# A change to a kernel

A Trainium2 kernel in raw Bass. Each change is traced through the code before it is run; then its result is given, and at the end why.

## The inputs

From the reference program:

~~~python
D_MODEL = 1024
BATCH = 1
SEQ = 256
DEPTH = 2
DEC_BATCH = 8
DEC_SEQ = 8
PAST_LEN = 1024
PAGE_SIZE = 128
N_A = DEPTH // 2
N_B = DEPTH - N_A
HEAD_DIM = 64
H_A = D_MODEL // HEAD_DIM
H_B = D_MODEL // HEAD_DIM
D_FF = ((8 * D_MODEL // 3 + 255) // 256) * 256
LORA_W = 64
LORA_A = 64
LORA_V = 32
LORA_G = 128
ATTN_BLOCK = 128
RMS_EPS = 1e-6
LNX_EPS = 64e-5
kernel_name = 'rwkv7_fox_yoco_macaron_step'
~~~

The reference program's inputs, by name, type and shape:

~~~text
x_prompt: float32 [1, 256, 1024]
x_sample: float32 [8, 8, 1024]
cache_k: float32 [80, 128, 16, 64]
cache_v: float32 [80, 128, 16, 64]
cache_logf: float32 [80, 128, 16]
state_wkv: float32 [1, 8, 16, 64, 64]
state_shift: float32 [1, 8, 1024]
page_table: int32 [8, 8]
ffn_norm: float32 [2, 2, 1024]
ffn_w_in: float32 [2, 2, 1024, 5632]
ffn_w_out: float32 [2, 2, 2816, 1024]
mix_norm: float32 [2, 1024]
rw_mu: float32 [1, 6, 1024]
rw_w_rkv: float32 [1, 3, 1024, 1024]
rw_w0: float32 [1, 1024]
rw_w1: float32 [1, 1024, 64]
rw_w2: float32 [1, 64, 1024]
rw_a0: float32 [1, 1024]
rw_a1: float32 [1, 1024, 64]
rw_a2: float32 [1, 64, 1024]
rw_v0: float32 [0, 1024]
rw_v1: float32 [0, 1024, 32]
rw_v2: float32 [0, 32, 1024]
rw_g1: float32 [1, 1024, 128]
rw_g2: float32 [1, 128, 1024]
rw_k_k: float32 [1, 1024]
rw_k_a: float32 [1, 1024]
rw_r_k: float32 [1, 16, 64]
rw_lnx_w: float32 [1, 1024]
rw_lnx_b: float32 [1, 1024]
rw_w_o: float32 [1, 1024, 1024]
kv_norm: float32 [1024]
w_kv: float32 [1024, 2048]
k_norm: float32 [64]
w_f: float32 [1024, 16]
b_f: float32 [16]
fox_w_q: float32 [1, 1024, 1024]
fox_q_norm: float32 [1, 64]
fox_w_o: float32 [1, 1024, 1024]
~~~

## The kernel

This version passes the check below. Parts that the changes do not touch are left out, as marked.

~~~python
from contextlib import ExitStack
import numpy as np
import concourse.bass as bass
from concourse import mybir
P = 128
D = 1024
DT = D // P
TP, BS, TS = 256, 8, 64
T = TP + TS
QS = TS // BS
H, HD = 16, 64
HP = H // 2
FF = 2816
FT = FF // P
PAST, PAGE = 1024, 128
PAGES = PAST // PAGE
C = 64
# ... lines 18 to 20 left out
SLOTS = 4
# ... lines 22 to 28 left out
AX = mybir.AxisListType
# ... lines 30 to 33 left out
    first, owner = {}, []
    def add(name, n, who="d"):
        first[name] = len(owner)
# ... lines 37 to 143 left out
    def take(slot, pieces=1):
# ... lines 145 to 148 left out
        for slot in slots:
# ... lines 150 to 173 left out
def const_arrays():
# ... lines 175 to 206 left out
    part, hd = i % C // H, i % H
# ... lines 208 to 223 left out
def build(nc, A, O):
    first, owner = plan_tiles()
# ... lines 226 to 243 left out
    with ExitStack() as ctx:
# ... lines 245 to 247 left out
        def S(name):
            if name not in sems:
                sems[name] = ctx.enter_context(nc.semaphore(name))
            return sems[name]
        TW = DT * T
        h_f = sb("h", [P, TW])
        with nc.sbuf_tensor("xn", [P, TW], F32) as xn_f, nc.sbuf_tensor("ring", [P, 3, 2 * SLAB], F32) as ring, \
                nc.sbuf_tensor("arena", [P, 11 * TW], F32) as arena, nc.sbuf_tensor("extra", [P, 2048], F32) as extra:
# ... lines 256 to 263 left out
        s_pr = [sb("root", [P, 3 * P]), sb("rs", [P, 3 * P])]
        root, rs = (x[:, 0:T] for x in s_pr)
        pt_sb = sb("pt_sb", [1, BS * PAGES], I32)
        ps = ctx.enter_context(nc.psum_tensor("ps", [P, 8, 512], F32))
# ... lines 268 to 315 left out
        tile_done = S("tile_done")
        dve_freed = S("dve_freed_bank")
        act_freed = S("act_freed_bank")
        def bank(t, n=512, rows_=P):
# ... lines 320 to 324 left out
        def slot_(slot, r=False):
# ... lines 326 to 328 left out
        def slab(slot, k, n=256):
            return slot_(slot)[:, 0:k * n].rearrange("p (k m) -> p k m", k=k)
        def part(s, hi):
            slot, k, _ = slabs[s]
# ... lines 333 to 360 left out
        G = [by_head(5, 4), by_head(9, 4)]
# ... lines 362 to 364 left out
        own_TY = G[1].rearrange("p h c -> p (h c)")[:, 0:1024].rearrange("p (s m c) -> p s m c", s=2, m=HP)
        own_T, own_Y = own_TY[:, 0, :, :], own_TY[:, 1, :, :]
        BK = [G[1].rearrange("p h c -> p (h c)")[:, (j + 2) * 512:(j + 3) * 512].rearrange(
# ... lines 368 to 373 left out
        state_in = [slot_(2)[:, SLAB + j * D:SLAB + (j + 1) * D] for j in range(2)]
        halves_of = [slice(0, HD), slice(HD, P)]
# ... lines 376 to 378 left out
        own = arena[:, 0:6 * TW].rearrange("p (s r) -> p s r", s=2)
# ... lines 380 to 384 left out
        by_chunk = [arena[:, n * TW:(n + 1) * TW].rearrange("p (c m t) -> p c m t", c=CHUNKS, m=DT) for n in (2, 4, 5)]
# ... lines 386 to 389 left out
        kT, k_raw = feat(arena[:, o_kT:o_kT + TW]), A_(2)
        v_tok = arena[:, o_v:o_v + 3 * D].rearrange("p (g d) -> p g d", g=3)
        k_tok = arena[:, o_kT - 3 * D:o_kT].rearrange("p (g d) -> p g d", g=3)
        o_q = PAGES * D
        q_f = feat(arena[:, o_q:o_q + TW])
        q_sq = feat(arena[:, o_q + TW:o_q + 2 * TW])
        oT, oT_lo, oT_hi = xn, xn_lo, feat(arena_r[:, o_q + TW:o_q + 2 * TW])
        assert o_q + 2 * TW + 3 * 256 <= o_kT
# ... lines 398 to 405 stand in the diff
            return ring[:, n // 4, n % 4 * D:n % 4 * D + D] if n < 8 else arena[:, o_xh + (n - 8) * D:o_xh + (n - 7) * D]
        def k_page_in(b, j):
            G = b * PAGES + j
            return S(f"k_page{G % K_BUFFERS}"), 16 * (G // K_BUFFERS + 1)
        y_tok = arena[:, 3 * TW:3 * TW + 3 * D].rearrange("p (g d) -> p g d", g=3)
        o7 = o_xh
        k_feat = [ring[:, 2, j * 2048:(j + 1) * 2048] for j in range(2)]
        p_row = arena[:, o7 + 4096:o7 + 5184]
        p_T = arena[:, o7 + 5184:o7 + 6336].rearrange("p (g c) -> p g c", g=9)
        nfk_rep = arena[:, o7 + 6336:o7 + 7360]
        mask_new = arena[:, o7 + 7360:o7 + 7872].rearrange("p (b k) -> p b k", b=BS)
        o_sum = arena[:, o7 + 7872:o7 + 7936]
        o_own = arena[:, o7 + 8000:o7 + 8256].rearrange("p (g d) -> p g d", g=4)
        s_new, sst = extra[:, 0:64], extra[:, 320:336]
        q_cur = [extra[:, 64:320], extra[:, 336:592]]
        nfk = extra[:, 640:1664].rearrange("p (b j h) -> p b j h", b=BS, j=PAGES)
# ... lines 422 to 434 left out
        SCORES = [[(out_bank + 2 * j + n) % 8 for n in range(2)] for j in range(2)]
        FOX, OUT = (out_bank + 4) % 8, (out_bank + 5) % 8
        P_TURNED = [(out_bank + n) % 8 for n in (6, 7)]
        OWN = P_TURNED[1]
# ... lines 439 to 443 left out
        def _(sp):
            free_at = [None] * SLOTS
            def load(slot, pieces, frees):
                if free_at[slot]:
                    sp.wait_ge(*free_at[slot])
                for dst, src in pieces:
                    sp.dma_start(dst, src).then_inc(S(f"slab{slot}"), 16)
                free_at[slot] = frees
            def free_after(s, sem, value):
                free_at[slabs[s][0]] = (sem, value)
            def load_slab(s, src):
                load(slabs[s][0], [(raw(s), src)], None)
            def group_page(G):
                page = sp.value_load(pt_sb[0:1, bass.ds(G, 1)], min_val=0, max_val=A["cache_k"].shape[0] - 1)
                sp.dma_start(k_grouped[bass.ds(G, 1)].rearrange("n g t x -> (n t) g x"),
# ... lines 459 to 467 left out
            def load_ffn(n, between=None, G=None):
                base, s0 = first[f"up{n}"], first_slab[f"up{n}"]
                w = w_in[n]
                for j in range(4):
                    if n == j == 0:
                        sp.dma_start(raw(0)[:, 0:4], cols(w, 0, 4, 0, 256)).then_inc(S("first_half"), 16)
# ... lines 474 to 478 left out
                if n == 0:
                    sp.wait_ge(S("pt_in"), 16)
                with sp.Fori(1, 5) as i:
                    for j in range(4):
                        sp.wait_ge(tile_done, i * 8 + (base - 8 + 2 * j + 2))
                        src = w[:, bass.ds(i * 512 + (j // 2 * 256 + j % 2 * FF), 256)]
                        slot = slabs[s0 + j][0]
                        sp.dma_start(slab(slot, DT), src.rearrange("(k p) m -> p k m", p=P)
                                     ).then_inc(S(f"slab{slot}"), 16)
# ... lines 488 to 506 left out
            sp.dma_start(const[:, 0:FIRST_CONST], A["const"][:, 0:FIRST_CONST]).then_inc(S("const_in"), 16)
            for g in range(2):
                sp.dma_start(xt[:, g, :], A["x_prompt"][0, g * P:(g + 1) * P, :]).then_inc(S(f"x_in{g}"), 16)
            sp.dma_start(xt[0:TS, 2, :], A["x_sample"].rearrange("b t d -> (b t) d")).then_inc(S("xs_in"), 16)
            sp.dma_start(par_f[:, 0:rows], A["params"]).then_inc(S("param_in"), 16)
            def other_consts():
                sp.dma_start(const[:, FIRST_CONST:], A["const"][:, FIRST_CONST:]).then_inc(S("consts_in"), 16)
                sp.dma_start(arena[0:BS, 6 * TW:6 * TW + D], A["state_shift"][0]).then_inc(S("shift_in"), 16)
                sp.dma_start(w_f, A["w_f"].rearrange("(k p) n -> p k n", p=P)).then_inc(S("wf_in"), 16)
                sp.dma_start(b_f[0:H, :], A["b_f"].rearrange("(h a) -> h a", a=1)).then_inc(S("wf_in"), 16)
                sp.dma_start(pt_sb[:, :], A["page_table"].rearrange("(a b) n -> a (b n)", a=1)).then_inc(S("pt_in"), 16)
            load_ffn(0, other_consts, 4)
            load(LORA, [(wa1[:, :, 0:64], A["rw_w1"][0].rearrange("(k p) m -> p k m", p=P)),
                        (wa1[:, :, 64:128], A["rw_a1"][0].rearrange("(k p) m -> p k m", p=P)),
                        (wa2[0:HD, :], A["rw_w2"][0]), (wa2[HD:P, :], A["rw_a2"][0])],
                 (tile_done, first["wa2"] + 2 * DT))
            sp.dma_start(g1, A["rw_g1"][0].rearrange("(k p) m -> p k m", p=P)).then_inc(S("gate_in"), 16)
            sp.dma_start(g2, A["rw_g2"][0]).then_inc(S("gate_in"), 16)
# ... lines 525 to 527 left out
            def store_states(p):
                sp.wait_ge(act_freed, freed["a"][first[f"SS{p}"] + 2])
                sp.dma_start(O["wkv_sample"][0, :, 2 * p:2 * p + 2, :, :].rearrange("b e i j -> (e i) b j"),
                             state_out[p % 3].rearrange("p (b j) -> p b j", b=BS)).then_inc(S(f"state_out{p % 3}"), 16)
            free_at[0] = (dve_freed, freed["d"][first[f"Y{CHUNKS - 1}"] + 2])
            free_at[1] = (tile_done, first[f"SS{HP - 1}"] + 2)
            free_at[2] = (tile_done, first["wo"] + 2)
            free_at[3] = (tile_done, first["wo"] + DT)
# ... lines 536 to 552 left out
            def page_of(b, j):
                G = b * PAGES + j
                return sp.value_load(pt_sb[0:1, G:G + 1], min_val=0, max_val=A["cache_k"].shape[0] - 1)
            def load_k(b, j):
                G = b * PAGES + j
                if G >= K_BUFFERS:
                    sp.wait_ge(S("page_turned"), G - K_BUFFERS + 1)
# ... lines 560 to 568 stand in the diff
                load_v(0, j)
            sp.wait_ge(S("k_grouped"), 16 * BS * PAGES)
            for q in range(2):
                sp.wait_ge(tile_done, first["q"] + 2 * q + 2)
                for j in range(4 * q, 4 * q + 4):
                    load_k(j // PAGES, j % PAGES)
            for j in range(4, 8):
                load_k(1, j)
# ... lines 577 to 585 stand in the diff
                s = first_slab["fo"] + q
                load_slab(s, cols(dense["fo"], 0, DT, 256 * q, 256))
                free_after(s, tile_done, first["fo"] + 2 * q + 2)
            for b in range(BS):
                for j in range(PAGES):
                    ahead, behind = b * PAGES + j + K_BUFFERS, b * PAGES + j - 4
                    if b == BS - 1 and j == 0:
                        load_output_slab(0)
                    if 2 * PAGES <= ahead < BS * PAGES:
                        load_k(ahead // PAGES, ahead % PAGES)
                    if behind >= PAGES:
# ... lines 597 to 603 stand in the diff
                t, g, j = first["y"] + i, i % 3, i // 3
                sp.wait_ge(*((act_freed, freed["a"][t + 1]) if i % 2 else (dve_freed, freed["d"][t + 1])))
                dst = O["y_prompt"][0, g * P:(g + 1) * P] if g < 2 else O["y_sample"].rearrange("b t d -> (b t) d")
                sp.dma_start(dst[:, j * 512:(j + 1) * 512], y_tok[0:P if g < 2 else TS, g, j * 512:(j + 1) * 512]
                             ).then_inc(S("y_stored"), 16)
            sp.wait_ge(S("y_stored"), 96)
        @block.tensor
        def _(pe):
# ... lines 612 to 619 left out
            def mm3(out, s, k, mt, x_hi, x_lo, first_, last):
                cs = slice(mt * P, (mt + 1) * P)
                pe.matmul(out, part(s, 1)[:, k, cs], x_hi, start=first_, stop=False)
                pe.matmul(out, part(s, 1)[:, k, cs], x_lo, start=False, stop=False)
                return pe.matmul(out, part(s, 0)[:, k, cs], x_hi, start=False, stop=last)
            def dve_done(t):
                pe.wait_ge(dve_freed, freed["d"][t + 1])
# ... lines 627 to 1132 left out
            def to_tokens(name, src, ready):
                for g, n in ((0, P), (1, P), (2, TS)):
# ... lines 1135 to 1143 left out
            to_tokens("v_tok", A_(0), lambda m: dve_done(first["vv"] + 7))
            to_tokens("k_tok", kT, lambda m: dve_done(first["k_rep"] + m))
# ... lines 1146 to 1148 left out
            for e, src in enumerate((LF, FT_)):
                for g, n in ((0, P), (1, P), (2, TS)):
# ... lines 1151 to 1155 left out
            pe.wait_ge(S("lfp_summed"), PAGES - 1)
            for j in range(2):
                t = first["fk_past"] + j
                begin(t)
                bs = slice(4 * j, 4 * j + 4)
                mmul(bank(t), K("later"), lfp[:, bs].rearrange("p b j h -> p (b j h)"), True, False)
                end(mmul(bank(t).rearrange("p (b j h) -> p b j h", b=4, j=PAGES)[:, :, 0:PAGES - 1], upto,
                         lfp[:, bs, 1:PAGES], False, True))
            t = first["fq_col"]
            begin(t)
            end(mmul(bank(t, TS), K("selcol")[0:H, :], FT_[:, TP:T]))
# ... lines 1167 to 1170 left out
            def head_groups(name, src):
                t = first[name]
                begin(t)
                out = bank(t).rearrange("p (c x t) -> p c x t", c=2, x=4)
                for x in range(4):
                    for g in range(4):
                        r = slice(32 * g, 32 * g + 32)
                        mm = mmul(out[r, :, x, :], ident[:, 32 * x:32 * x + 32], src[:, 2 * g:2 * g + 2, TP:T])
                end(mm)
            def turn_probabilities(b):
                for half in range(2):
                    pe.wait_ge(S("p_row"), b * 3 + half + 1)
                    if b:
                        pe.wait_ge(*((S("pT_ready"), 3 * b - 1) if half else (S("o_out"), 2 * b)))
                    for m in range(4):
                        c = (4 * half + m) * P
                        mm = pe.transpose(ps[:, P_TURNED[half], m * P:(m + 1) * P], p_row[:, c:c + P], ident)
                    mm.then_inc(S("p_turned"), 1)
                pe.wait_ge(S("p_row"), b * 3 + 3)
                pe.transpose(ps[0:TS, SCORES[b % 2][1], 0:P], p_row[:, PAST:PAST + TS], ident).then_inc(S("p_turned"), 1)
# ... lines 1191 to 1202 left out
            def query_rep(name, n, parts, rn):
                for g in range(4):
                    t, r = first[name] + g, slice(32 * g, 32 * g + 32)
# ... lines 1206 to 1214 left out
            query_totals("q_norm_s", TP, TS, 1, DT)
            pe.wait_ge(S("q_rn"), 1)
            query_rep("q_rep_s", TS, 1, rs[:, 0:TS])
            query_totals("q_norm", 0, P, 2, DT + 1)
            dve_done(first["q_rep_s"] + 3)
            head_groups("q_own", q_f)
            def fox_scores(hd):
                m, e = hd // 2, hd % 2
                if e:
                    pe.wait_ge(S("fox_scored"), hd)
                elif m:
                    pe.wait_ge(S("o_hi"), m)
                if hd == 0:
                    pe.wait_ge(S("nF_ready"), 1)
                    dve_done(first["q_rep"] + 1)
                pr = halves_of[e]
                pe.matmul(ps[:, FOX, 0:3 * P], head_pick[pr, hd:hd + 1].to_broadcast([HD, P]), nF[pr, :],
                          start=True, stop=False, skip_group_check=True)
                pe.matmul(ps[:, FOX, 0:P], q_f[pr, m, 0:P], kT[pr, m, 0:P], start=False, stop=False,
                          skip_group_check=True)
                pe.matmul(ps[:, FOX, P:3 * P], q_f[pr, m, P:2 * P], kT[pr, m, 0:2 * P], start=False, stop=True,
                          skip_group_check=True).then_inc(S("fox_scores"), 1)
            def fox_turn(hd):
                pe.wait_ge(S("p_ready"), hd + 1)
                if hd % 2:
                    pe.wait_ge(S("fox_pT"), hd)
                else:
                    pe.wait_ge(S("fox_scored"), hd + 2)
                for j in range(3):
                    mm = pe.transpose(ps[:, FOX, j * P:(j + 1) * P], s_pr[hd % 2][:, j * P:(j + 1) * P], ident)
                mm.then_inc(S("fox_turned"), 1)
            def fox_values(m):
                pe.wait_ge(S("fox_pT"), 2 * m + 2)
                for e in range(2):
                    vc, pr = slice((2 * m + e) * HD, (2 * m + e + 1) * HD), halves_of[e]
                    mmul(ps[pr, FOX, 0:P], v_tok[:, 0, vc], pT[:, e, 0:P])
                    mmul(ps[pr, FOX, P:2 * P], v_tok[:, 0, vc], pT[:, e, P:2 * P], True, False)
                for e in range(2):
                    vc, pr = slice((2 * m + e) * HD, (2 * m + e + 1) * HD), halves_of[e]
                    mm = mmul(ps[pr, FOX, P:2 * P], v_tok[:, 1, vc], pT[:, e, 2 * P:3 * P], False, True)
                mm.then_inc(S("fox_values"), 1)
            def unit_scores(b, u):
                if u == 0:
                    pe.wait_ge(S("q_cur"), b + 1)
                if u % 2 == 0:
                    pe.wait_ge(S("nfk_rep"), 2 * b + u // 2 + 1)
                    if b > 1:
                        pe.wait_ge(S("p_row"), (b - 2) * 3 + u // 2 + 1)
                        if u:
                            pe.wait_ge(S("pT_ready"), 3 * (b - 1))
                pe.wait_ge(S("page_turned"), b * PAGES + 2 * u + 2)
                bk, c0 = SCORES[b % 2][u // 2], u % 2 * 256
                for j in range(2):
                    pe.matmul(ps[:, bk, c0 + j * P:c0 + (j + 1) * P],
                              nfk_rep[:, (2 * u + j) * P:(2 * u + j + 1) * P], ident,
                              start=(j == 0), stop=False, is_transpose=True, skip_group_check=True)
                keys = k_feat[u % 2].rearrange("p (n f x u) -> p x n f u", n=2, f=4, x=DT)
                for e in range(2):
                    for c in range(4):
                        x = 2 * c + e
                        mm = pe.matmul(ps[32 * c:32 * c + 32, bk, c0:c0 + 256].rearrange(
                                           "p (n u f) -> p n f u", n=2, f=4),
                                       q_cur[b % 2][:, x * 32:x * 32 + 32], keys[:, x],
                                       start=False, stop=(e == 1), skip_group_check=True)
                mm.then_inc(S("unit_scored"), 1)
            def own_scores(b):
                act_done(first["k_own"])
                if b:
                    pe.wait_ge(S("pT_ready"), 3 * b - 1)
                for e in range(2):
                    for c in range(4):
                        x = 2 * c + e
                        mm = mmul(ps[32 * c:32 * c + 32, OWN, 0:TS], q_cur[b % 2][:, x * 32:x * 32 + 32],
# ... lines 1288 to 1294 stand in the diff
                    pe.wait_ge(S("o_sum"), b)
                if j < PAGES:
                    pe.wait_ge(S(f"v_page{j}"), b * 16 + 16)
                values = v.rearrange("p (g c d) -> p c g d", g=4, c=4)
                for c in range(4):
                    mm = mmul(ps[32 * c:32 * c + 32, OUT, 0:256].rearrange("p (g d) -> p g d", g=4),
                              p_T[0:v.shape[0], j, 32 * c:32 * c + 32], values[:, c], j == 0, j == PAGES)
                mm.then_inc(S("v_page_free") if j < PAGES else S("outputs_done"), 1)
            def turn_output(b):
                pe.wait_ge(S("o_sum"), b + 1)
                for pr in halves_of:
                    mm = mmul(ps[pr, P_TURNED[0], 0:P], o_sum, ident)
                mm.then_inc(S("o_turned"), 1)
            unit_scores(0, 0)
# ... lines 1309 to 1358 stand in the diff
            for mt in range(2):
                first_outputs(mt, slice(T - P, T))
            gemm("fo", oT_hi, oT_lo, parts=range(1, 4))
            ffn(3)
            for j in range(2):
                for g, n in ((0, P), (1, P), (2, TS)):
                    t = first["y"] + 3 * j + g
                    begin(t)
                    for m in range(4 * j, 4 * j + 4):
                        if g == 0:
                            dve_done(first["down3"] + m)
# ... lines 1370 to 1372 left out
        def _(act):
            def filled(t):
                act.wait_ge(tile_done, t + 1)
            def hi(s):
                slot, k, value = slabs[s]
                act.wait_ge(S(f"slab{slot}"), value)
# ... lines 1379 to 1394 left out
            def root_mean(name):
                t = first["norm_" + name]
                filled(t)
                act.activation(root[:, :], bank(t, T), ACT.Sqrt, bias=eps, scale=1.0 / D).then_inc(act_freed, 1)
# ... lines 1399 to 1404 left out
            def ffn(n):
                base, s0 = first[f"up{n}"], first_slab[f"up{n}"]
                d0 = freed["d"][base]
                def ups(i):
                    for j in range(4):
                        slot, _, value = slabs[s0 + j + 2]
                        act.wait_ge(S(f"slab{slot}"), i * 16 + value)
# ... lines 1412 to 1469 left out
            act.activation(rms_col, bank(t, 3), ACT.Sqrt, bias=eps, scale=1.0 / D).then_inc(act_freed, 1)
# ... lines 1471 to 1555 left out
            def copy_removal_products(c):
# ... lines 1557 to 1561 left out
                for hf in range(2):
                    for e in range(2):
                        act.wait_ge(dve_freed, freed["d"][first[f"G{'ab'[hf]}{c}"] + e + 1])
# ... lines 1565 to 1687 left out
            for g, n in ((0, P), (1, P), (2, TS)):
                for j in range(2):
                    t = first["v_tok"] + 2 * g + j
                    filled(t)
                    act.activation(v_tok[0:n, g, j * 512:(j + 1) * 512], bank(t, 512, n), ACT.Copy).then_inc(act_freed, 1)
# ... lines 1693 to 1698 left out
            def query_square(m, cs):
                act.activation(q_sq[:, m, cs], q_f[:, m, cs], ACT.Square).then_inc(S("q_sq"), 1)
# ... lines 1701 to 1716 left out
            def page_exp(b, g):
                act.wait_ge(S("less_max"), b + 1)
                act.activation(p_row[:, g * 512:(g + 1) * 512], ps[:, SCORES[b % 2][g], :], ACT.Exp,
                               bias=sst[:, 4:5], accum_out=sst[:, 11 + g:12 + g]).then_inc(S("p_row"), 1)
            def own_exp(b):
                act.activation(p_row[:, PAST:PAST + TS], s_new, ACT.Exp,
                               bias=sst[:, 4:5], accum_out=sst[:, 13:14]).then_inc(S("p_row"), 1)
            def probability_copy(b):
                if b:
                    act.wait_ge(S("outputs_done"), b)
                for half in range(2):
                    act.wait_ge(S("p_turned"), 3 * b + half + 1)
                    act.activation(p_T[:, 4 * half:4 * half + 4, :],
                                   ps[:, P_TURNED[half], :].rearrange("p (g c) -> p g c", g=4), ACT.Copy
                                   ).then_inc(S("pT_ready"), 1)
                act.wait_ge(S("p_turned"), 3 * b + 3)
                act.activation(p_T[0:TS, 8, :], ps[0:TS, SCORES[b % 2][1], 0:P], ACT.Copy).then_inc(S("pT_ready"), 1)
            def fox_columns(hd):
                act.wait_ge(S("fox_turned"), hd + 1)
                act.activation(pT[:, hd % 2, :], ps[:, FOX, 0:3 * P], ACT.Copy).then_inc(S("fox_pT"), 1)
            def fox_exp(hd):
                act.wait_ge(S("s_ready"), hd + 1)
                s, st = s_pr[hd % 2], fstat[:, hd % 2, :]
                act.activation(s[:, 0:P], s[:, 0:P], ACT.Exp, bias=st[:, 4:5], accum_out=st[:, 6:7]
                               ).then_inc(S("e_ready"), 1)
                act.activation(s[:, P:3 * P], s[:, P:3 * P], ACT.Exp, bias=st[:, 5:6], accum_out=st[:, 7:8]
                               ).then_inc(S("e_ready"), 1)
# ... lines 1744 to 1754 left out
            def past_forget(b, half):
                if b:
                    act.wait_ge(S("unit_scored"), 4 * b if half else 4 * b - 2)
                elif not half:
                    act.wait_ge(dve_freed, freed["d"][first["q"] + DT])
                    act.wait_ge(S("nF_ready"), 1)
                nf = nfk[:, b, 4 * half:4 * half + 4, :].rearrange("p j h -> p (j h)")
                act.activation(nfk_rep[:, 512 * half:512 * half + 512].rearrange("p (n q) -> p n q", q=QS),
                               nf.unsqueeze(2).to_broadcast([P, 4 * H, QS]), ACT.Copy
                               ).then_inc(S("nfk_rep"), 1)
            past_forget(0, 0)
            query_root("q_norm", TS, P)
            act.wait_ge(S("q_cur"), 1)
            own_columns("q_own", q_f)
# ... lines 1769 to 1800 stand in the diff
            act.wait_ge(S("o_out"), 2 * BS)
            act.activation(oT_hi[:, :, TP:T], oT[:, :, TP:T], ACT.Copy).then_inc(S("o_hi"), 1)
            gemm("fo", "ffn3")
            ffn(3)
            for i in (1, 3, 5):
                t, g, j = first["y"] + i, i % 3, i // 3
                n = P if g < 2 else TS
# ... lines 1808 to 1810 left out
        def _(dve):
            steps = [0]
            def link(ins):
                steps[0] += 1
                ins.then_inc(S("dve_step"), 1)
                dve.wait_ge(S("dve_step"), steps[0])
# ... lines 1817 to 1820 left out
            TT, TS_, STT, CP = dve.tensor_tensor, dve.tensor_scalar, dve.scalar_tensor_tensor, dve.tensor_copy
# ... lines 1822 to 1862 left out
            def ffn(n):
                base, s0 = first[f"up{n}"], first_slab[f"up{n}"]
                def ups(i):
                    for j in range(4):
# ... lines 1867 to 1887 left out
                        for mt in range(2):
                            f = 2 * (j // 2) + mt
                            dve.wait_ge(S("hid_hi"), i * 4 + (n * FT + f + 1))
                            low(hid_lo[:, bass.ds(i * 4 + f, 1), :], hid[:, bass.ds(i * 4 + f, 1), :],
                                hid_hi[:, bass.ds(i * 4 + f, 1), :]).then_inc(S("hid_split"), 1)
# ... lines 1893 to 2308 left out
            TS_(upto, K("later"), -1.0, 1.0, ALU.mult, ALU.add).then_inc(S("upto_ready"), 1)
# ... lines 2310 to 2342 left out
            def turn_page(b, j):
                unit = (b * PAGES + j) // 2
                if unit >= 2:
                    dve.wait_ge(S("unit_scored"), unit - 1)
                dve.wait_ge(*k_page_in(b, j))
                dve.transpose(k_feat[unit % 2][:, j % 2 * D:(j % 2 + 1) * D], k_page(b, j)).then_inc(S("page_turned"), 1)
# ... lines 2349 to 2359 left out
            def prompt_scaled(g):
                t = first["q_rep"] + g
                filled(t)
                x = q_f.rearrange("p (e g) t -> p g e t", e=2)[:, g, :, 0:TP]
                free(STT(x, x, hn_scale[:, 1:2], bank(t).rearrange("p (e t) -> p e t", e=2), ALU.mult, ALU.mult))
# ... lines 2365 to 2381 left out
            query_reciprocal("q_norm_s", 0, TS)
            dve.memset(mask_new.rearrange("p b k -> p (b k)"), NEG).then_inc(S("mask_step"), 1)
            sample_scaled()
            dve.wait_ge(S("mask_step"), 1)
            for b in range(BS):
                ins = CP(mask_new[:, b, b * QS:(b + 1) * QS], K("new"))
# ... lines 2388 to 2392 left out
            query_reciprocal("q_norm", TS, P)
            dve.wait_ge(S("mask_step"), 2)
            link(TT(mask_new, mask_new, F_row.unsqueeze(1).to_broadcast([P, BS, TS]), ALU.subtract))
            def fox_scored(hd):
                s, st = s_pr[hd % 2], fstat[:, hd % 2, :]
                dve.wait_ge(S("fox_scores"), hd + 1)
                TT(s[:, :], ps[:, FOX, 0:3 * P], K("causal"), ALU.add).then_inc(S("fox_scored"), 1)
                dve.wait_ge(S("fox_scored"), hd + 1)
                dve.tensor_reduce(st[:, 0:1], s[:, 0:P], AX.X, ALU.max)
                link(dve.tensor_reduce(st[:, 1:2], s[:, P:3 * P], AX.X, ALU.max))
                link(TT(st[:, 2:4], st[:, 0:2], F_tok[:, 0:2, hd], ALU.add))
                TT(st[:, 4:6], F_tok[:, 0:2, hd], st[:, 2:4], ALU.subtract).then_inc(S("s_ready"), 1)
            def fox_sums(hd):
# ... lines 2406 to 2422 stand in the diff
            def probability_sums(b):
                dve.wait_ge(S("p_row"), b * 3 + 3)
                link(dve.tensor_reduce(sst[:, 8:9], sst[:, 11:14], AX.X, ALU.add))
                link(dve.reciprocal(sst[:, 9:10], sst[:, 8:9]))
            def scaled_output(b):
                dve.wait_ge(S("outputs_done"), b + 1)
                link(STT(o_own, ps[:, OUT, 0:256].rearrange("p (g d) -> p g d", g=4), sst[:, 9:10],
                         K("quarter").unsqueeze(2).to_broadcast([P, 4, HD]), ALU.mult, ALU.mult))
                dve.tensor_reduce(o_sum, o_own.rearrange("p g d -> p d g"), AX.X, ALU.add).then_inc(S("o_sum"), 1)
            for j in range(4, PAGES):
# ... lines 2433 to 2469 stand in the diff
            dve.wait_ge(S("o_hi"), BS + 1)
            low(oT_lo[:, :, TP:T], oT[:, :, TP:T], oT_hi[:, :, TP:T]).then_inc(S("o_split"), 1)
            lo(first_slab["fo"] + 1)
            residual("fo", "ffn3")
            ffn(3)
            dve.wait_ge(dve_freed, freed["d"][first["down3"] + DT])
            for i in (0, 2, 4):
                t, g, j = first["y"] + i, i % 3, i // 3
                n = P if g < 2 else TS
# ... lines 2479 to 2481 left out
        def _(pool):
# ... lines 2483 to 2490 left out
            rows_sh = arena[0:BS + 1, 3 * TW:3 * TW + D]
            pool.dma_start(O["shift_prompt"].rearrange("n b d -> (n b) d"), rows_sh[0:1, :]).then_inc(S("shift_stored"), 16)
            pool.dma_start(O["shift_sample"].rearrange("n b d -> (n b) d"), rows_sh[1:BS + 1, :]).then_inc(S("shift_stored"), 16)
            def state_in_(b):
                if b >= 2:
                    pool.wait_ge(tile_done, first[f"state_in{b // 2 - 1}"] + b % 2 + 1)
                pool.dma_start(state_in[b % 2][0:HD, :].rearrange("p (g j) -> p g j", g=H),
                               A["state_wkv"][0, b].rearrange("g i j -> i g j")).then_inc(S(f"state_in{b % 2}"), 16)
# ... lines 2499 to 2531 left out
            for name, src in (("v", v_tok), ("k", k_tok)):
                for g in range(3):
# ... lines 2534 to 2539 left out
                    pool.dma_start(dst, src[0:P if g < 2 else TS, g, :]).then_inc(S(name + "_stored"), 16)
            pool.wait_ge(S("logf_tok_ready"), 1)
            pool.dma_start(O["logf_prompt"][0].rearrange("(g p) h -> p g h", p=P), lf_tok[:, 0:2, :]).then_inc(S("logf_stored"), 16)
            pool.dma_start(O["logf_sample"].rearrange("b t h -> (b t) h"), lf_tok[0:TS, 2, :]).then_inc(S("logf_stored"), 16)
            pool.wait_ge(tile_done, first["logf_tok"] + 1)
            pool.wait_ge(S("pt_in"), 16)
            with pool.Fori(0, BS) as b:
                for j in range(PAGES):
                    page = pool.value_load(pt_sb[0:1, bass.ds(b * PAGES + j, 1)], min_val=0,
                                           max_val=A["cache_k"].shape[0] - 1)
                    pool.dma_start(lfp[:, bass.ds(b, 1), j, :].rearrange("p b h -> p (b h)"),
                                   A["cache_logf"][bass.ds(page, 1)].rearrange("a t h -> (a t) h")
                                   ).then_inc(S("lfp_in"), 16)
            pool.wait_ge(S("lfp_in"), 16 * BS * PAGES)
            for n, j in enumerate(range(PAGES - 2, -1, -1)):
# ... lines 2555 to 2558 left out
            def queries(b):
                if b >= 2:
                    pool.wait_ge(S("s_done"), b - 1)
# ... lines 2562 to 2565 left out
            def probabilities(hd):
                s, st = s_pr[hd % 2], fstat[:, hd % 2, :]
                pool.wait_ge(S("fox_sums"), hd + 1)
                pool.tensor_tensor(s[:, 0:P], s[:, 0:P], st[:, 8:9].to_broadcast([P, P]), ALU.mult)
                pool.tensor_tensor(s[:, P:3 * P], s[:, P:3 * P], st[:, 9:10].to_broadcast([P, 2 * P]), ALU.mult
                                   ).then_inc(S("p_ready"), 1)
# ... lines 2572 to 2575 left out
            pool.wait_ge(S("group_ready"), 1)
            pool.wait_ge(act_freed, freed["a"][first["q_own"] + 1])
            queries(1)
            probabilities(0)
            for b in range(1, BS):
                probabilities(2 * b - 1)
# ... lines 2582 to 2589 stand in the diff
            pool.wait_ge(S("logf_stored"), 32)
            pool.wait_ge(S("k_stored"), 48)
            pool.wait_ge(S("v_stored"), 48)
def param_rows(inputs):
    rows = [np.reshape(inputs[name], (-1, P)) for name in PARAMS]
    rows += [np.tile(np.reshape(inputs[name], (1, HD)), 2) for name in ("k_norm", "fox_q_norm")]
    return np.ascontiguousarray(np.concatenate(rows, 0).T)
_INS = ["x_prompt", "x_sample", "cache_k", "cache_v", "cache_logf", "state_wkv", "state_shift", "page_table",
# ... lines 2598 to 2600 left out
_OUTS = [("y_prompt", (1, TP, D)), ("y_sample", (BS, QS, D)), ("k_prompt", (1, TP, H, HD)),
         ("v_prompt", (1, TP, H, HD)), ("logf_prompt", (1, TP, H)), ("wkv_prompt", (1, 1, H, HD, HD)),
         ("shift_prompt", (1, 1, D)), ("k_sample", (BS, QS, H, HD)), ("v_sample", (BS, QS, H, HD)),
         ("logf_sample", (BS, QS, H)), ("wkv_sample", (1, BS, H, HD, HD)), ("shift_sample", (1, BS, D))]
def kernel(**inputs):
# ... lines 2606 to 2608 left out
    arrays, A, O = {}, {}, {}
# ... lines 2610 to 2613 left out
    for name, a in given.items():
        arrays["in_" + name] = a
        A[name] = nc.dram_tensor("in_" + name, a.shape, mybir.dt.from_np(a.dtype), kind="ExternalInput").ap()
    for name, shape in _OUTS:
        O[name] = nc.dram_tensor("out_" + name, shape, F32, kind="ExternalOutput").ap()
    build(nc, A, O)
    r = run_bass_kernel_spmd(nc, [arrays], core_ids=[0])
    return tuple(r.results[0]["out_" + name] for name, _ in _OUTS)
~~~

## The check

Each version is built for the chip and then run in the instruction-level simulator with its race detector on. The run must end, and the outputs must be finite and agree with the reference within bounds. A version can fail by a data race, a semaphore race, a deadlock, NaN or inf, wrong values, a read of memory that it has not written, or a refusal by the build. The simulator fills memory that was never written with NaN and refuses most reads of bytes that still belong to an earlier tile. The race detector takes semaphore waits and drains, with what follows from them, as order. Queue order serves between TensorE's matmuls and transposes, except in the row-tile case below; on another engine it does not order a compute instruction's write after an earlier compute instruction's read, whatever the distance. It also counts as data races, when nothing orders them, two engines on one PSUM bank and 32-partition quadrant, reads included; two matmuls from different row tiles of one tiling mode into one bank and quadrant; and two Pool instructions in which different Q7 cores both read or both write the same 16 partitions, the cores being counted from each operand's start partition. A wait on an engine's compute instruction covers its earlier compute instructions. Most reads of SBUF or PSUM bytes last written under another tensor's name are refused, padding included.

## Change 1, to the kernel above

~~~diff
--- before.py
+++ after.py
@@ -398,8 +398,8 @@
         o_pT = o_q + 2 * TW
         pT = arena[:, o_pT:o_pT + 768].rearrange("p (j c) -> p j c", j=2)
         fstat = sb("fstat", [P, 2, 10])
-        def v_page(j):
-            return arena[:, j * D:(j + 1) * D]
+        def v_page(b, j):
+            return arena[:, j * D:(j + 1) * D] if b < BS - 1 else k_page(b, j)
         K_BUFFERS = 12
         def k_page(b, j):
             n = (b * PAGES + j) % K_BUFFERS
@@ -560,9 +560,11 @@
                 sp.dma_start(k_page(b, j), k_grouped[G].rearrange("g (u f) x -> (g u) (f x)", f=4)
                              ).then_inc(k_page_in(b, j)[0], 16)
             def load_v(b, j):
-                if b:
+                if b == BS - 1:
+                    sp.wait_ge(S("page_turned"), b * PAGES + j + 1)
+                elif b:
                     sp.wait_ge(S("v_page_free"), (b - 1) * PAGES + j + 1)
-                sp.dma_start(v_page(j), A["cache_v"][bass.ds(page_of(b, j), 1)].rearrange("a t h d -> (a t) (h d)")
+                sp.dma_start(v_page(b, j), A["cache_v"][bass.ds(page_of(b, j), 1)].rearrange("a t h d -> (a t) (h d)")
                              ).then_inc(S(f"v_page{j}"), 16)
             sp.wait_ge(tile_done, first["down2"] + DT)
             for j in range(PAGES):
@@ -577,9 +579,8 @@
             sp.wait_ge(tile_done, first["q"] + DT)
             for j in range(4):
                 load_k(1, j)
-            for slot in range(2):
-                last = max(G for G in range(BS * PAGES) if G % K_BUFFERS // 4 == slot)
-                free_at[slot] = (S("page_turned"), last + 1)
+            free_at[0] = (S("v_page_free"), BS * PAGES)
+            free_at[1] = (S("page_turned"), max(G for G in range(BS * PAGES) if G % K_BUFFERS // 4 == 1) + 1)
             free_at[2] = (S("unit_scored"), 4 * BS)
             free_at[3] = (S("outputs_done"), BS)
             def load_output_slab(q):
@@ -597,7 +598,7 @@
                         load_v(behind // PAGES, behind % PAGES)
             for j in range(4, PAGES):
                 load_v(BS - 1, j)
-            for q in (3, 1, 2):
+            for q in range(1, 4):
                 load_output_slab(q)
             load_ffn(3)
             for i in range(6):
@@ -1288,7 +1289,7 @@
                                   kT[:, x, TP:T], e == 0, e == 1)
                 mm.then_inc(S("s_done"), 1)
             def page_outputs(b, j):
-                v = v_page(j) if j < PAGES else v_tok[0:TS, 2, :]
+                v = v_page(b, j) if j < PAGES else v_tok[0:TS, 2, :]
                 if j % 4 == 0:
                     pe.wait_ge(S("pT_ready"), 3 * b + j // 4 + 1)
                 if j == 0 and b:
@@ -1309,50 +1310,57 @@
             unit_scores(0, 1)
             pe.wait_ge(S("q_rn"), 2)
             query_rep("q_rep", P, 2, rs[:, TS:TS + P])
+            head_groups("k_own", kT)
             unit_scores(0, 2)
-            head_groups("k_own", kT)
             fox_scores(0)
             unit_scores(0, 3)
             own_scores(0)
-            fox_scores(1)
             for b in range(1, BS):
                 unit_scores(b, 0)
-                fox_turn(2 * b - 2)
+                if b == 1:
+                    fox_scores(1)
+                else:
+                    fox_turn(2 * b - 2)
+                turn_probabilities(b - 1)
                 unit_scores(b, 1)
-                turn_probabilities(b - 1)
+                for j in range(4):
+                    page_outputs(b - 1, j)
+                own_scores(b)
+                if b == 1:
+                    fox_turn(0)
                 fox_turn(2 * b - 1)
                 fox_values(b - 1)
-                for j in range(4):
-                    page_outputs(b - 1, j)
-                fox_scores(2 * b)
                 unit_scores(b, 2)
                 for j in range(4, PAGES + 1):
                     page_outputs(b - 1, j)
+                fox_scores(2 * b)
+                unit_scores(b, 3)
                 fox_scores(2 * b + 1)
-                unit_scores(b, 3)
-                own_scores(b)
                 turn_output(b - 1)
             b = BS - 1
             fox_turn(2 * b)
+            turn_probabilities(b)
+            for j in range(4):
+                page_outputs(b, j)
             fox_turn(2 * b + 1)
-            turn_probabilities(b)
+            for j in range(4, PAGES + 1):
+                page_outputs(b, j)
             fox_values(b)
-            for j in range(PAGES + 1):
-                page_outputs(b, j)
             def first_outputs(mt, cs):
                 t = first["fo"] + mt
                 if cs.start == 0:
                     begin(t)
                 for k in range(DT):
+                    if cs.start == mt == 0 and k == DT - 1:
+                        pe.wait_ge(S("o_split"), 1)
                     mm = mm3(ps[:, t % 8, cs], first_slab["fo"], k, mt, oT_hi[:, k, cs], oT_lo[:, k, cs],
                              k == 0, k == DT - 1)
                 if cs.stop == T:
                     end(mm)
             split(first_slab["fo"])
             pe.wait_ge(S("o_low"), BS - 1)
-            pe.wait_ge(S("o_split"), 1)
+            first_outputs(0, slice(0, T - P))
             pe.wait_ge(S("o_out"), 2 * (BS - 1))
-            first_outputs(0, slice(0, T - P))
             turn_output(b)
             first_outputs(1, slice(0, T - P))
             pe.wait_ge(S("o_split"), 2)
@@ -1769,32 +1777,36 @@
             past_forget(0, 1)
             own_columns("k_own", kT)
             past_forget(1, 0)
-            fox_exp(0)
             for b in range(1, BS):
-                last = b == BS - 1
-                fox_exp(2 * b - 1)
-                fox_columns(2 * b - 2)
+                past_forget(b, 1)
                 page_exp(b - 1, 0)
                 page_exp(b - 1, 1)
                 own_exp(b - 1)
-                past_forget(b, 1)
-                probability_copy(b - 1)
+                if b == 1:
+                    fox_exp(0)
+                    probability_copy(0)
+                    fox_exp(1)
+                    fox_columns(0)
+                else:
+                    fox_columns(2 * b - 2)
+                    probability_copy(b - 1)
+                    fox_exp(2 * b - 1)
                 fox_columns(2 * b - 1)
                 fox_out(b - 1)
-                if not last:
+                if b < BS - 1:
                     past_forget(b + 1, 0)
                 else:
                     hi(first_slab["fo"])
                 fox_exp(2 * b)
                 output_columns(b - 1)
-            fox_exp(2 * BS - 1)
             b = BS - 1
-            fox_columns(2 * b)
             page_exp(b, 0)
-            fox_columns(2 * b + 1)
             page_exp(b, 1)
             own_exp(b)
+            fox_columns(2 * b)
             probability_copy(b)
+            fox_exp(2 * b + 1)
+            fox_columns(2 * b + 1)
             fox_out(b)
             output_columns(b)
             hi(first_slab["fo"] + 1)
@@ -2406,17 +2418,27 @@
                 st = fstat[:, hd % 2, :]
                 dve.wait_ge(S("e_ready"), 2 * hd + 2)
                 dve.reciprocal(st[:, 8:10], st[:, 6:8]).then_inc(S("fox_sums"), 1)
+            def last_probabilities(hd):
+                fox_sums(hd)
+                dve.wait_ge(S("fox_sums"), hd + 1)
+                s, st = s_pr[hd % 2], fstat[:, hd % 2, :]
+                TS_(s[:, 0:P], s[:, 0:P], st[:, 8:9], None, ALU.mult)
+                TS_(s[:, P:3 * P], s[:, P:3 * P], st[:, 9:10], None, ALU.mult).then_inc(S("p_ready"), 1)
             def out_low(m):
                 dve.wait_ge(S("o_hi"), m + 1)
                 low(oT_lo[:, m, 0:TP], oT[:, m, 0:TP], oT_hi[:, m, 0:TP]).then_inc(S("o_split"), 1)
             def half_max(b):
                 dve.wait_ge(S("unit_scored"), 4 * b + 2)
                 dve.tensor_reduce(sst[:, 0:1], ps[:, SCORES[b % 2][0], :], AX.X, ALU.max)
+            def own_max(b):
+                dve.wait_ge(S("s_done"), b + 1)
+                if b:
+                    dve.wait_ge(S("p_row"), b * 3)
+                link(TT(s_new, ps[:, OWN, 0:TS], mask_new[:, b, :], ALU.add))
+                dve.tensor_reduce(sst[:, 2:3], s_new, AX.X, ALU.max)
             def less_max(b):
-                dve.wait_ge(S("s_done"), b + 1)
-                link(TT(s_new, ps[:, OWN, 0:TS], mask_new[:, b, :], ALU.add))
-                dve.tensor_reduce(sst[:, 1:2], ps[:, SCORES[b % 2][1], :], AX.X, ALU.max)
-                link(dve.tensor_reduce(sst[:, 2:3], s_new, AX.X, ALU.max))
+                dve.wait_ge(S("unit_scored"), 4 * b + 4)
+                link(dve.tensor_reduce(sst[:, 1:2], ps[:, SCORES[b % 2][1], :], AX.X, ALU.max))
                 link(dve.tensor_reduce(sst[:, 10:11], sst[:, 0:3], AX.X, ALU.max))
                 link(TT(sst[:, 3:4], sst[:, 10:11], fq_all[:, b:b + 1], ALU.add))
                 TT(sst[:, 4:5], fq_all[:, b:b + 1], sst[:, 3:4], ALU.subtract).then_inc(S("less_max"), 1)
@@ -2433,37 +2455,42 @@
                 turn_page(0, j)
             prompt_scaled(0)
             prompt_scaled(1)
+            half_max(0)
             turn_page(1, 0)
             turn_page(1, 1)
+            own_max(0)
+            less_max(0)
             fox_scored(0)
-            prompt_scaled(2)
-            prompt_scaled(3)
-            fox_scored(1)
-            half_max(0)
-            less_max(0)
-            fox_sums(0)
             for b in range(1, BS):
                 last = b == BS - 1
                 turn_page(b, 2)
                 turn_page(b, 3)
-                fox_sums(2 * b - 1)
+                if b == 1:
+                    prompt_scaled(2)
+                    prompt_scaled(3)
+                    fox_scored(1)
+                    fox_sums(0)
                 turn_page(b, 4)
                 turn_page(b, 5)
-                probability_sums(b - 1)
+                fox_sums(2 * b - 1)
                 turn_page(b, 6)
                 turn_page(b, 7)
+                half_max(b)
+                own_max(b)
+                probability_sums(b - 1)
+                scaled_output(b - 1)
                 fox_scored(2 * b)
-                scaled_output(b - 1)
                 if not last:
                     turn_page(b + 1, 0)
                     turn_page(b + 1, 1)
+                less_max(b)
                 fox_scored(2 * b + 1)
-                fox_sums(2 * b)
-                half_max(b)
-                less_max(b)
-            fox_sums(2 * BS - 1)
+                if not last:
+                    fox_sums(2 * b)
             b = BS - 1
+            last_probabilities(2 * b)
             lo(first_slab["fo"])
+            last_probabilities(2 * b + 1)
             probability_sums(b)
             out_low(b)
             scaled_output(b)
@@ -2582,8 +2609,8 @@
                 if b + 1 < BS:
                     queries(b + 1)
                 out_low(b - 1)
-                probabilities(2 * b)
-            probabilities(2 * BS - 1)
+                if b + 1 < BS:
+                    probabilities(2 * b)
             pool.wait_ge(S("shift_stored"), 32)
             pool.wait_ge(S("wkv_prompt_out"), 32)
             states_stored(pool)
~~~

### Trace

1. The hunks in order.
   - `v_page(b, j)`: for b = 7 it returns the key buffer `k_page(7, j)`.
   - `load_v`: for b = 7 it waits on `page_turned`.
   - `free_at[0]` becomes `v_page_free` 64; slot 1 keeps its `page_turned` value.
   - Output slabs are loaded in order 1, 2, 3.
   - PE: `k_own` moves before `unit_scores(0, 2)`. `fox_scores(1)` and `fox_turn(0)` move. `turn_probabilities(b-1)` comes before `unit_scores(b, 1)`. `own_scores(b)` comes before `unit_scores(b, 2)`. The tail and the `o_split` 1 wait move.
   - ACT: exps and copies are reordered.
   - DVE: `last_probabilities` is new, `less_max` is split into `own_max` and `less_max`, and `prompt_scaled(2)` and `(3)` move after `less_max(0)`.
   - Pool: `probabilities(14)` and `(15)` are dropped.

2. Last value pages. G = 56+j modulo 12 gives 8, 9, 10, 11, 0, 1, 2, 3, so j = 0..3 lie in the arena and j = 4..7 in ring row 0. `load_v(7, j)` waits for `page_turned` ≥ 57+j, which is the DVE transpose that read that very buffer. No later key page exists, since `ahead < BS * PAGES`. The access is ordered.

3. Could `load_output_slab(0)` at b = 7, j = 0 wait for `v_page_free` 64 before the loads that produce it? The slot of slab 0 is set in lines left out. The old order (3, 1, 2) fits q = 3 on slot 0 (old value 64), q = 0 on slot 1 (value 56), q = 1 on slot 2 and q = 2 on slot 3. Under that map slab 3 goes last, after all value loads, and its wait can be met. Nothing printed shows a cycle.

4. `q_cur`. `own_scores(b)` now raises `s_done` to b+1 while `unit_scores(b, 2)` and `(b, 3)` still have to read `q_cur[b % 2]`. Pool `queries(b+2)` waits for `s_done` ≥ b+1 only. Is the overwrite early? In Pool's iteration b+1 it follows `probabilities(2b+1)`, which waits for `fox_sums` ≥ 2b+2. DVE issues `fox_sums(2b+1)` after `turn_page(b+1, 5)`, whose unit is 4b+6 and which waits for `unit_scored` ≥ 4b+5. That exceeds 4b+4, the count after `unit_scores(b, 3)`. For b = 0 the numbers are unit 6, wait 5, needed 4. Closed by the wait in `turn_page`.

5. `OWN` shares a bank with `P_TURNED[1]`. `own_scores(b)` waits for `pT_ready` 3b-1, which is the ACT copy of half 1 of b-1. DVE's `own_max(b)` reads the bank after `s_done` b+1. The next transpose into it waits for `p_row` 3b+2, which comes after `less_max(b)` and so after the linked read. `s_new` is rewritten after `p_row` ≥ 3b, the end of `own_exp(b-1)`. Both hold.

6. `last_probabilities(14)`: `reciprocal` increments `fox_sums` to 15 and DVE waits for it. The two `TS_` follow in place on SBUF with [P, 1] scalars, which is legal on VectorE. The second raises `p_ready` to 15. Pool's last call is `probabilities(13)`, giving 14. The counts agree.

7. Which banks do the `q_rep` tiles take, now that `prompt_scaled(2)` and `(3)` run later? With o = `out_bank`, the banks are `SCORES[0]` = o, o+1; `SCORES[1]` = o+2, o+3; `FOX` = o+4; `OUT` = o+5; `P_TURNED` = o+6, o+7. The definition of `out_bank` is left out, but the passing version narrows it. There PE wrote o, o+1, o+4, o+7 (`own_scores(0)`) and o+2 (`unit_scores(1, 0)`) with no wait reaching `prompt_scaled(2)`. The latest DVE-side waits were `page_turned` 10, `fox_scored` 1 and `dve_done(first["q_rep"] + 1)`, all earlier in DVE's stream. As that version has neither a race nor wrong values, q_rep+2 and q_rep+3 must lie among o+3, o+5, o+6. `query_rep` takes `first[name] + g` and `bank(t)` goes round the eight banks, so they are adjacent: q_rep+2 is o+5 (`OUT`) and q_rep+3 is o+6 (`P_TURNED[0]`). Then q_rep+1 is o+4, `FOX`, which matches `fox_scores(0)` waiting on exactly `dve_done(first["q_rep"] + 1)`.

8. The new first trip. DVE's stream is `half_max(0)`, `turn_page(1, 0)`, `turn_page(1, 1)`, `own_max(0)`, `less_max(0)`, `fox_scored(0)`, `turn_page(1, 2)`, `turn_page(1, 3)`, `prompt_scaled(2)`, `prompt_scaled(3)`, `fox_scored(1)`. PE's is `unit_scores(1, 0)` (`page_turned` 10), `fox_scores(1)` (`fox_scored` 1), then `turn_probabilities(0)`. Half 0 of the last waits only for `p_row` ≥ 1; `if b:` is false. It then transposes into `ps[:, P_TURNED[0], ...]`, bank o+6.

9. Does `p_row` 1 imply `prompt_scaled(3)` by some other way? ACT's `page_exp(0, 0)` waits for `less_max` 1, raised before `prompt_scaled(2)`. The ACT instructions before it are `past_forget(1, 0)`, needing `unit_scored` 2, and `past_forget(1, 1)`, needing `unit_scored` 4. `own_columns("k_own", kT)` depends on PE's `k_own` tile, which is issued before unit (0, 2). None comes after `prompt_scaled(3)`. Formerly `less_max(0)` stood after `prompt_scaled(3)` and carried this order; the move removed it. PE's write to o+6 and DVE's read of `bank(first["q_rep"] + 3)` are therefore unordered, in the same bank and all quadrants. The Trainium skill's page "PSUM — Partial Sum Buffer" says such an overlap is not arbitrated and raises a collision error.

10. `OUT`: `page_outputs(0, 0)` waits for `pT_ready` 1 and `v_page0`. `unit_scores(1, 1)` before it waits for `page_turned` 12, from `turn_page(1, 3)`, still ahead of `prompt_scaled(2)`. The ACT copy behind `pT_ready` 1 follows `fox_exp(0)`, which needs `s_ready` 1 from `fox_scored(0)`. So bank o+5 has the same fault against `prompt_scaled(2)`.

11. Is there a cycle in this stretch? `fox_scored(1)` needs `fox_scores` 2, issued by PE before `turn_probabilities(0)`. `fox_turn(0)` needs `fox_scored` 2 and `p_ready` 1, which follow. `probability_copy(0)` needs `p_turned` 1, given without ACT's later work. Everything proceeds.

12. Weighing. Slab order, value pages, `q_cur` and `OWN` hold on the printed lines. The missing order between `prompt_scaled(2)`/`(3)` and PE's first writes to `P_TURNED[0]` and `OUT` exists on every schedule. Wrong queries could follow if PE wins, but the detector would meet the race first. The bank numbers rest on a deduction, since `out_bank` is unseen. The forecast is a data race on PSUM in the first trip, b = 1.

Verdict before the run: it fails with a data race (chance of passing: 10 in 100).

### Result

The version failed with a data race.

~~~text
PsumBankConflict: PSUM bank conflict (core 0): DVE READ(ps) and the earlier PE WRITE(ps) both use PSUM bank 1, partitions 0-31, and nothing orders them: the earlier instruction is PE instruction #8534 and engine DVE is only synchronized with PE instructions through #8517.
Prior Instruction I-10268 :  PE Matmult out=[dt.float32@ps_set+896:[[4096, 128], [1, 128]]] in=[dt.float32@const_set:[[3029, 128], [1, 128]], dt.float32@arena_set+24192:[[28160, 128], [1, 128]]] start_tensor_calc=True stop_tensor_calc=True is_transpose=True tile_size=(128, 128) tile_position=(0, 0)  update:S[p_turned]++1
Current Instruction I-16646 : DVE TensorScalarPtr wait:S[tile_done]>=562 out=[dt.float32@arena_set+9152:[[28160, 128], [1280, 2], [1, 256]]] in=[dt.float32@arena_set+9152:[[28160, 128], [1280, 2], [1, 256]], dt.float32@small_set+508:[[800, 128], [1, 1]], dt.float32@ps_set+512:[[4096, 128], [1, 512]]] op0=AluOpType.mult reverse0=False op1=AluOpType.mult reverse1=False apply_transpose=False is_tensor_scalar_addr=False is_scalar_tensor_tensor=True is_tensor_tensor_scan=False negate_second_output=False  update:S[dve_freed_bank]++1
~~~

## Trying a fix

Step 9 found it: `p_turned` Matmult I-10268 is half 0 of `turn_probabilities(0)`, and I-16646, reading `ps_set+512`, is `prompt_scaled(3)`, so `P_TURNED[0]` is bank 1. Step 10's `OUT` fault is its twin. PE needs `dve_done(first["q_rep"] + 3)` first; this keeps the reorder.

~~~diff
--- before.py
+++ after.py
@@ -1320,4 +1320,5 @@
                 if b == 1:
                     fox_scores(1)
+                    dve_done(first["q_rep"] + 3)
                 else:
                     fox_turn(2 * b - 2)
~~~

The wait counts the release after `prompt_scaled(3)` and so covers `prompt_scaled(2)`: PE's first writes to `P_TURNED[0]` and `OUT` both follow it. The risk is a deadlock, but before those reads DVE needs only `fox_scores(0)`, `own_scores(0)`, `unit_scores(0, 3)` and loaded key pages, none of them behind the new wait. A later fault in the reordered tail or in left-out lines could still show; the printed counts there agree. Chance of passing: 84 in 100.

The patched version failed with a semaphore race.

~~~text
SemaphoreRace: PE (I-11193) waits for semaphore $123 v_page0 >= 112, which can be met by SP (I-1863) (incremented it to 112) and also by SP (I-1985) (incremented it to 128): on hardware the wait may pass after either.
~~~

### A second try, on top of the first

The bank fault is gone; the first cause was right, and a fault of change 1 in `load_v` now shows. PE's wait `v_page0` >= 112 is `page_outputs(6, 0)`, 6 * 16 + 16. The increment to 112 is likely `load_v(6, 0)`, the one to 128 `load_v(7, 0)`. Formerly the latter waited for `v_page_free` 49, raised by PE after that very wait. Change 1's branch waits only for `page_turned` 57, a transpose that says nothing of either, so both loads may be in flight on one semaphore. The slip holds for all eight j. A repair that keeps the last load on `v_page{j}` must order its increment after the wait or after the counted ones. SP waiting for `v_page{j}` 16 * b does the second; restoring `v_page_free` would undo the early load.

~~~diff
--- before.py
+++ after.py
@@ -563,4 +563,5 @@
                 if b == BS - 1:
                     sp.wait_ge(S("page_turned"), b * PAGES + j + 1)
+                    sp.wait_ge(S(f"v_page{j}"), b * 16)
                 elif b:
                     sp.wait_ge(S("v_page_free"), (b - 1) * PAGES + j + 1)
~~~

For b = 7 the wait is 112, the full count of seven loads of 16, so the eighth is issued only after all that PE's wait counts has landed. SP issued those seven earlier in its own stream, so no cycle arises. `p_ready`, now raised by Pool and then DVE, stays ordered: `fox_scored(14)` waits for `fox_scores` 15, issued after PE's wait for 14. Left-out lines after this point remain the risk. Chance of passing: 85 in 100.

The patched version passed the check.

The passing run confirms that the two waits suffice under the check; the patched version was not run on a chip. The patch cures both faults. It gives up overlap between loading page (7, j) and the landing of page (6, j); separate semaphores for the last pages would keep it. The first forecast's "needs only" left out `filled(t)`, met by earlier PE work. The `OUT` order was not tested alone.

## Why change 1 failed

The rule, from the stated check: two engines on one bank and quadrant need an order. In the passing kernel several waits gave it. PE's wait for `p_row` 1 came after `less_max(0)` on DVE and after `fox_exp(1)` on ACT, which waits for `s_ready` 2; both of these came after `prompt_scaled(3)`. The waits for `fox_scored` 2 and `p_ready` 1 in `fox_turn(0)` and for `page_turned` 12 in `unit_scores(1, 1)` also stood ahead of `turn_probabilities(0)` on PE. The fault needs the PE move too, since `fox_scored(1)` still follows `prompt_scaled(3)`.

The rule of the second fault, for loads on one semaphore: an increment that a wait does not count must be ordered after the wait or after the increments it does count. `v_page_free` had given the first.

A chip would be exposed to both. The PSUM page describes an error and wrong reads on overlap, and PE could overwrite the factors before they are read. The DMA page reports stale data on trn2 when two DMAs in flight share one semaphore.

The trace in hindsight. Step 9 decided the first fault, with the right bank and the missing order, but for the old order it names only `less_max(0)`. Its "the move removed it" falls short: the waits of `fox_turn(0)` on PE and the place of `fox_exp(1)` on ACT carried the order too, and had to change as well. Step 7 rested on the left-out `out_bank`; the first message settles it: q_rep+3 is bank 1, so `out_bank` is 3 and `OUT` bank 0.

Step 12 is false in "value pages ... hold on the printed lines". Step 2 checked only the bytes of the buffers and not the completion semaphore, and the run of the first try showed the race there.

Step 10's `OUT` fault was not reported by any run; in the patched version the same `dve_done` precedes that write.

To carry over. When an access to a PSUM bank, or an instruction whose wait or increment joins two engines' accesses to it, is moved, find what still orders those accesses. When a reload's wait is changed, check its completion semaphore as well as its buffer.
